# A change to a kernel

A Trainium2 kernel in raw Bass. Each change is traced through the code before it is run; then its result is given, and at the end why.

## The inputs

From the reference program:

~~~python
D_MODEL = 1024
BATCH = 1
SEQ = 256
DEPTH = 1
DN_HEADS = 8
DN_HEAD_DIM = 128
DN_WIDTH = DN_HEADS * DN_HEAD_DIM
DN_CONV = 4
DN_CHUNK = 64
MOBA_HEADS = 8
MOBA_HEAD_DIM = 128
MOBA_WIDTH = MOBA_HEADS * MOBA_HEAD_DIM
MOBA_BLOCK = 256
MOBA_TOPK = 3
MOBA_QCHUNK = 16
REL_BUCKETS = 32
REL_MAX_DIST = 2048
N_BRANCH = 2
SPLITS = (3 * DN_WIDTH, DN_WIDTH, DN_HEADS, DN_HEADS, 3 * MOBA_WIDTH, MOBA_WIDTH, N_BRANCH * D_MODEL)
D_IN_PROJ = sum(SPLITS)
NORM_EPS = 1e-6
NEG_INF = -1e30
kernel_name = 'hybrid_deltanet_moba_block'
_drawn_inputs = setup_inputs
def setup_inputs(seed: int = 0) -> dict:
    key = jax.random.key(seed)
    ks = jax.random.split(key, 12)
    f32 = jnp.float32
    x = jax.random.normal(ks[0], (BATCH, SEQ, D_MODEL), f32)
    norm_pre_w = 1.0 + 0.1 * jax.random.normal(ks[1], (D_MODEL,), f32)
    w_in = jax.random.normal(ks[2], (D_MODEL, D_IN_PROJ), f32) * D_MODEL ** -0.5
    b_gate = 0.1 * jax.random.normal(ks[3], (N_BRANCH * D_MODEL,), f32)
    conv_w = jax.random.normal(ks[4], (DN_CONV, 3 * DN_WIDTH), f32) * DN_CONV ** -0.5
    dn_a_log = jnp.log(jax.random.uniform(ks[5], (DN_HEADS,), f32, minval=1.0, maxval=16.0))
    dt = jnp.exp(jax.random.uniform(ks[6], (DN_HEADS,), f32, minval=math.log(1e-3), maxval=math.log(1e-1)))
    dn_dt_bias = dt + jnp.log(-jnp.expm1(-dt))
    dn_onorm_w = 1.0 + 0.1 * jax.random.normal(ks[7], (DN_HEAD_DIM,), f32)
    rel_bias = 0.5 * jax.random.normal(ks[8], (REL_BUCKETS, MOBA_HEADS), f32)
    w_branch = jax.random.normal(ks[9], (N_BRANCH, DN_WIDTH, D_MODEL), f32) * DN_WIDTH ** -0.5
    w_out = jax.random.normal(ks[10], (D_MODEL, D_MODEL), f32) * D_MODEL ** -0.5
    norm_post_w = 1.0 + 0.1 * jax.random.normal(ks[11], (D_MODEL,), f32)
    return {'x': x, 'norm_pre_w': norm_pre_w, 'w_in': w_in, 'b_gate': b_gate, 'conv_w': conv_w,
            'dn_a_log': dn_a_log, 'dn_dt_bias': dn_dt_bias, 'dn_onorm_w': dn_onorm_w,
            'rel_bias': rel_bias, 'w_branch': w_branch, 'w_out': w_out, 'norm_post_w': norm_post_w}
def setup_inputs(seed=0):
    import zlib
    import numpy as np
    out = dict(_drawn_inputs(seed))
    spreads = {}
    factors = {}
    for name, (base, spread) in spreads.items():
        noise = np.random.default_rng([zlib.crc32(name.encode()), seed]).standard_normal(out[name].shape)
        drawn = base * np.exp(spread * noise) if base else spread * noise
        out[name] = __import__('jax').numpy.asarray(drawn.astype(out[name].dtype))
    for name, factor in factors.items():
        out[name] = (out[name] * factor).astype(out[name].dtype)
    return out
~~~

## The kernel

This version passes the check below. Parts that the changes do not touch are left out, as marked.

~~~python
from contextlib import ExitStack
import numpy as np
import concourse.bass as bass
from concourse import mybir
F32 = mybir.dt.float32
F32R = mybir.dt.float32r
ALU = mybir.AluOpType
ACT = mybir.ActivationFunctionType
AX_X = mybir.AxisListType.X
P = 128
HALF = P // 2
D = 1024
SEQ = 256
NC = SEQ // P
KT = D // P
HEADS = 8
EPS = 1e-6
NEG_INF = -1e30
BUCKETS, MAX_DIST = 32, 2048
SCALE = float(P) ** -0.5
CONV = 4
BLK = 32
NBLK = P // BLK
SLOTS = 4
LEAD = 2
WARM = 7
FIRST = "KVKKVKKVKKVKVVVV"
K_TILES = [n for n, kind in enumerate(FIRST) if kind == "K"]
V_TILES = [n for n, kind in enumerate(FIRST) if kind == "V"]
EARLY = 12
GATES_A = len(FIRST)
HEAD0 = GATES_A + EARLY
PER_HEAD = 6
GATES_B = HEAD0 + HEADS * PER_HEAD
BRANCH0 = GATES_B + 2 * KT - EARLY
OUT0 = BRANCH0 + 2 * KT
TILES = OUT0 + KT
A0, A_STRIDE = 3 * HEAD0, 3 * PER_HEAD
U0, W0, UW_STRIDE = 99, 111, 16
TOKENS = {10: 0, 16: 1, 19: 2, 24: 3, 27: 4, 32: 5, 35: 6, 40: 7}
SIM = {28: 0, 29: 1, 30: 2, 31: 3, 36: 4, 37: 5, 43: 6, 44: 7}
E0 = 26
PAIRS = BLK // 2
STEPS = 18
SUB_AT = [58, 59, 59, 61, 62, 64, 65, 67, 68, 70, 73, 73, 74, 76, 77, 79, 81, 82]
COL_Q, COL_K, COL_V, COL_ZA = 0, D, 2 * D, 3 * D
COL_BD = 4 * D
COL_B = COL_BD + 2 * HEADS
HEAD_COLS = [COL_Q, COL_V, COL_B + D, COL_B, COL_ZA, COL_B + 3 * D]
COL_VB = COL_B + 2 * D
COL_GATE = COL_B + 4 * D
R_GATE, R_PRE, R_ON, ROWS = CONV * 24, CONV * 24 + 16, CONV * 24 + 24, CONV * 24 + 25
C_ID, C_ONE, C_TRI, C_ALL = (P * i for i in range(4))
BIAS_W = 384
def shape_constants():
    i = np.arange(P)
    row, col = i[:, None], i[None, :]
# ... lines 58 to 70 left out
def build(nc, x, norm_pre_w, w_in, b_gate, conv_w, dn_a_log, dn_dt_bias, dn_onorm_w, rel_bias, w_branch, w_out,
          norm_post_w, consts, onehot, out):
    with ExitStack() as ctx:
        def sb(name, shape, dt=F32):
            return ctx.enter_context(nc.sbuf_tensor(name, shape, dt))
        def sem(name):
            return ctx.enter_context(nc.semaphore(name))
        banks = ctx.enter_context(nc.psum_tensor("banks", [P, 8 * 512], F32))
        bank = [banks[:, 512 * i:512 * i + 512] for i in range(8)]
        bA, bB, bC, bD, bE, bF = bank[2:]
# ... lines 81 to 104 left out
        ssqk = sb("ssqk", [P, NC, HEADS])
# ... lines 106 to 109 left out
        kT_all = sb("kT_all", [P, HEADS, SEQ])
        k0_all = sb("k0_all", [P, HEADS, P])
# ... lines 112 to 126 left out
        junk = sb("junk", [P, 512])
# ... lines 128 to 137 left out
        products = sub[:, D + 512:2 * D + 512]
        def two(start):
            return sub[:, start:start + 256].rearrange("p (c n) -> p c n", c=NC)
# ... lines 141 to 153 left out
        bias_rows = nc.dram_tensor("bias_rows", [HEADS, BIAS_W], F32, kind="Internal").ap()
        g_rows = nc.dram_tensor("g_rows", [HEADS, SEQ], F32, kind="Internal").ap()
        m_blocks = nc.dram_tensor("m_blocks", [HEADS * NC, NBLK, BLK, BLK], F32, kind="Internal").ap()
        t_blocks = nc.dram_tensor("t_blocks", [HEADS * NC, NBLK, BLK, BLK], F32, kind="Internal").ap()
        ident = cst[:, C_ID:C_ID + P]
# ... lines 159 to 161 left out
        def tap(k, w, h):
            col = 24 * k + 8 * w + h
            return vec[:, col:col + 1]
        def one(a):
            return a.rearrange("p (a n) -> p a n", a=1)
        def chunks(a):
            return a.rearrange("p (c n) -> p c n", c=NC)
        def lo_done(n):
            return 2 if isinstance(n, int) and n == 0 else n + 3
# ... lines 171 to 178 left out
        s_G_p = sem("s_G_p")
# ... lines 180 to 206 left out
        s_g_out = sem("s_g_out")
        s_gs = sem("s_gs")
        s_grow = sem("s_grow")
        s_gv = sem("s_gv")
        s_gz = sem("s_gz")
        s_hT = sem("s_hT")
        s_h_hi = sem("s_h_hi")
        s_h_lo = sem("s_h_lo")
        s_hi = sem("s_hi")
        s_vn = sem("s_vn")
        s_hot = sem("s_hot")
        s_ident = sem("s_ident")
        s_k0 = sem("s_k0")
        s_kact = sem("s_kact")
        s_ks_p = sem("s_ks_p")
        s_ksq = sem("s_ksq")
        s_kt_p = sem("s_kt_p")
        s_la = sem("s_la")
        s_lo = sem("s_lo")
        s_m2 = sem("s_m2")
        s_m32 = sem("s_m32")
        s_m_hi = sem("s_m_hi")
        s_m_lo = sem("s_m_lo")
        s_mdiag = sem("s_mdiag")
        s_lac = sem("s_lac")
        s_mx = sem("s_mx")
        s_nk = sem("s_nk")
        s_nmx = sem("s_nmx")
        s_o0_p = sem("s_o0_p")
        s_o1_p = sem("s_o1_p")
        s_o_f = sem("s_o_f")
# ... lines 238 to 310 left out
        def _(sp):
# ... lines 312 to 318 left out
            def load(n, t, src):
                if t % 2 == 0 and not (isinstance(n, int) and n < SLOTS):
                    sp.wait_ge(s_lo, n)
                slot = t % SLOTS
                sp.dma_start(raw[:, slot, :].rearrange("p (k n) -> p k n", k=src.shape[1]), src).then_inc(s_raw[slot], 16)
            def w_tile(col):
                return w_in[:, col:col + P].rearrange("(k p) n -> p k n", p=P)
            def first_load(n):
                kind, i = FIRST[n], FIRST[:n].count(FIRST[n])
                if kind == "K":
                    load(n, n, w_tile(COL_K + P * i))
                else:
                    col = COL_VB + 512 * (i // 4)
                    load(n, n, w_in[256 * (i % 4):256 * (i % 4) + 256, col:col + 512].rearrange("(k p) n -> p k n", p=P))
# ... lines 333 to 367 left out
        def _(pool):
# ... lines 369 to 382 left out
            pool.wait_ge(s_hi, 1)
            for half in range(2):
                cols = slice(D // 2 * half, D // 2 * half + D // 2)
                pool.tensor_tensor(w_lo[:, 0, cols], raw[:, 0, cols], w_hi[:, 0, cols].bitcast(F32),
                                   ALU.subtract).then_inc(s_lo, 1)
                pool.wait_ge(s_lo, half + 1)
            pool.memset(T_all[:], 0.0).then_inc(s_T_zero, 1)
            pool.memset(t0, 0.0).then_inc(s_t_init, 1)
            pool.wait_ge(s_t_init, 1)
            for a in range(2):
                pool.memset(sub[HALF * a:HALF * a + HALF, D + a:D + 512:BLK + 2], 1.0).then_inc(s_t_init, 1)
                pool.wait_ge(s_t_init, a + 2)
            pool.wait_ge(s_T_zero, 1)
            def norms(q):
                heads = slice(2 * q, 2 * q + 2)
                pool.wait_ge(s_ksq, 4 * q + 4)
                pool.tensor_scalar(tk[:, 0, :, heads], ssqk[:, :, heads], 0.25, EPS, ALU.mult, ALU.add).then_inc(s_nk, 1)
                pool.wait_ge(s_nk, 2 * q + 1)
                pool.tensor_tensor(tk[:, 1, :, heads], tk[:, 0, :, heads], power[:, 1], ALU.pow).then_inc(s_nk, 1)
                pool.wait_ge(s_nk, 2 * q + 2)
                pool.tensor_tensor(tab[:, 0:2, heads], tk[:, 1, :, heads], gt[:, 11, :, heads], ALU.mult).then_inc(s_sig, 1)
                pool.wait_ge(s_sig, 2 * q + 1)
                pool.tensor_tensor(tab[:, 6, heads], tab[:, 0, heads], tab[:, 8, heads], ALU.mult).then_inc(s_sig, 1)
                pool.wait_ge(s_sig, 2 * q + 2)
            def value_norms(q):
                heads = slice(2 * q, 2 * q + 2)
                pool.tensor_tensor(tab[:, 2:4, heads], tk[:, 0, :, heads], power[:, 0], ALU.pow).then_inc(s_vn, 1)
                pool.wait_ge(s_vn, q + 1)
            def mask_decay(half):
                pool.wait_ge((s_E_in, s_E_in2)[half], 16)
                part = E_all[:, 4 * half:4 * half + 4].rearrange("p h c n -> p (h c) n")
                pool.affine_select(part, part, [[0, 4 * NC], [1, P]], ALU.is_ge, NEG_INF, base=0,
                                   channel_multiplier=-1).then_inc(s_Em, 1)
                pool.wait_ge(s_Em, half + 1)
            def store_blocks(half):
                pool.wait_ge(s_la, 8 * half + 8)
                for b in range(NBLK):
                    part = slice(BLK * b, BLK * b + BLK)
                    pool.dma_start(m_blocks[8 * half:8 * half + 8, b].rearrange("a r n -> r a n"),
                                   la_all[part, 4 * half:4 * half + 4, :, part].rearrange("p h c n -> p (h c) n")
                                   ).then_inc((s_M_out, s_M_out2)[half], 16)
            def load_blocks(half):
                pool.wait_ge((s_M_out, s_M_out2)[half], 16 * NBLK)
                for a in range(2):
                    lane = HALF * a + BLK * half
                    pool.dma_start(m0[lane:lane + BLK, :], m_blocks[8 * half:8 * half + 8].rearrange(
                        "a b r n -> (a b) (r n)")).then_inc((s_M_in, s_M_in2)[half], 16)
# ... lines 430 to 487 left out
            def q_norm(g):
                pool.wait_ge(s_qsq, 2 * g + 2)
                pool.tensor_scalar(rnq[:, g % 2, :], ssq[:], 4 * EPS, EPS * P, ALU.add, ALU.mult).then_inc(s_rnq, 1)
                pool.wait_ge(s_rnq, g + 1)
            def o_norm(g):
                pool.wait_ge(s_so, 2 * g + 2)
                pool.tensor_tensor(so[:, 2:4], so[:, 0:2], rnq[:, g % 2, :], ALU.add).then_inc(s_f, 1)
                pool.wait_ge(s_f, 2 * g + 1)
                pool.tensor_tensor(so[:, 6:8], so[:, 2:4], tiny[:, 8:10], ALU.pow).then_inc(s_f, 1)
                pool.wait_ge(s_f, 2 * g + 2)
            def compact(g):
                if g >= 2:
                    pool.wait_ge(s_x_p, 2 * g - 2)
                la = la_all[:, g]
                pool.tensor_copy(lac[:, g % 2, 0, :].rearrange("p (b c x) -> p b c x", b=2, c=NC),
                                 la.rearrange("p c (b x) -> p b c x", b=2)[:, :, :, BLK:HALF]).then_inc(s_lac, 1)
                pool.tensor_copy(lac[:, g % 2, 1, :].rearrange("p (c x) -> p c x", c=NC), la[:, :, HALF:]).then_inc(s_lac, 1)
                pool.wait_ge(s_lac, 2 * g + 2)
# ... lines 506 to 529 left out
        def _(sa):
            ac = nc.scalar.activation
            def split_hi(n, t, turn):
                sa.wait_ge(s_raw[t % SLOTS], 16 * turn)
                if not (isinstance(n, int) and n < SLOTS):
                    sa.wait_ge(s_tile, n - SLOTS + 1)
                nc.scalar.copy(w_hi[:, t % SLOTS, :], raw[:, t % SLOTS, :]).then_inc(s_hi, 1)
            sa.wait_ge(s_x_in[0], 16)
            ac(flat_bias[:, 0:D], xin[:, 0, :], ACT.Square, scale=D ** -0.5, accum_out=tiny[:, 0:1]).then_inc(s_pre_sq[0], 1)
            sa.wait_ge(s_x_in[1], 16)
            ac(flat_bias[:, D:D + D // 2], xin[:, 1, 0:D // 2], ACT.Square, scale=D ** -0.5,
               accum_out=tiny[:, 1:2]).then_inc(s_pre_sq[1], 1)
            sa.wait_ge(s_pre_r, 4)
            ac(xn[:, 0, 0:D // 2], xin[:, 0, 0:D // 2], ACT.Copy, scale=tiny[:, 2:3]).then_inc(s_pre_x[0], 1)
# ... lines 544 to 550 left out
            sa.wait_ge(s_bd_w, 16)
            nc.scalar.copy(wbd2[:, :, 0:2 * HEADS], wbd[:]).then_inc(s_bd_hi, 1)
            def gates(S):
                if S == 7:
                    sa.wait_ge(s_bd, 1)
                    ac(gt[:, 0], bd[:, :, 0:HEADS], ACT.Tanh, scale=0.5).then_inc(s_ga, 1)
                    sa.wait_ge(s_gv, 2)
                    ac(gt[:, 2], gt[:, 1], ACT.Abs).then_inc(s_ga, 1)
                    sa.wait_ge(s_ga, 2)
                    ac(gt[:, 3], gt[:, 2], ACT.Exp, scale=-1.0).then_inc(s_ga, 1)
                    sa.wait_ge(s_small, 32)
                    ac(tiny[:, 16:24], alog[:], ACT.Exp).then_inc(s_ga, 1)
                    sa.wait_ge(s_gs, 1)
                    ac(gt[:, 5], gt[:, 4], ACT.Ln).then_inc(s_ga, 1)
                elif S == 13:
                    sa.wait_ge(s_gc, 3)
                    ac(tab[:, 7, :], tab[:, 5, :], ACT.Exp).then_inc(s_tab, 1)
                    ac(tab[:, 8, :], gt[:, 9, 0], ACT.Exp).then_inc(s_tab, 1)
            def decay(i):
                h, c = i // NC, i % NC
                sa.wait_ge(s_Em, h // 4 + 1)
                ac(E_all[:, h, c, :], E_all[:, h, c, :], ACT.Exp, bias=ng[:, c, h:h + 1]).then_inc(s_E, 1)
            def key_front(j, s):
                a = j % 2
                if s == 0:
                    sa.wait_ge(s_tile, K_TILES[j] + 1)
                    if j >= 2:
                        sa.wait_ge(s_kact, j - 1)
                    ac(acc[:, a, :], bank[a][:, 0:SEQ], ACT.Copy, scale=tap(CONV - 1, 1, j)).then_inc(s_tap0, 1)
                elif s == 2:
                    sa.wait_ge(s_tap, 3 * j + 3)
                    ac(tacc[:, a, :], acc[:, a, :], ACT.Tanh, scale=0.5).then_inc(s_tanh, 1)
            def key_tokens(j):
                sa.wait_ge(s_kt_p, j + 1)
                ps = bD[:, 0:256]
                for c in range(NC):
                    if j or c:
                        sa.wait_ge(s_ksq, 2 * j + c)
                    ac(junk[:, 0:P], ps[:, P * c:P * c + P], ACT.Square,
                       accum_out=ssqk[:, c, j:j + 1]).then_inc(s_ksq, 1)
                nc.scalar.copy(k0_all[:, j, :], ps[:, 0:P]).then_inc(s_k0, 1)
            def value_front(i):
                group, c = i // NC, i % NC
                if c == 0:
                    sa.wait_ge(s_vg_p, group + 1)
                else:
                    sa.wait_ge(s_tile, V_TILES[4 * group + 3] + 1)
                nc.scalar.copy(vtok_all[:, c, 512 * group:512 * group + 512],
                               ((bE, bF), (bB, bE))[group][c]).then_inc(s_vtok, 1)
            def gate_front(g):
                n = GATES_A + g if g < EARLY else GATES_B + g - EARLY
                sa.wait_ge(s_tile, n + 1)
                if g >= EARLY:
                    sa.wait_ge(s_A, g - EARLY + 1)
                ac((th_a[:, g, :] if g < KT else th_b[:, g - KT, :]), bank[n % 2][:, 0:SEQ], ACT.Tanh, scale=0.5,
                   bias=vec_half[:, R_GATE + g:R_GATE + g + 1]).then_inc(s_gate_th, 1)
            def front(h, s):
# ... lines 608 to 615 left out
                if t < 2:
                    if t == 0:
                        sa.wait_ge(s_kact, HEADS)
                        if h:
                            sa.wait_ge(s_act, h)
                    ac(acc[:, t, :], ps, ACT.Copy, scale=tap(CONV - 1, 2 * t, h)).then_inc(s_tap0, 1)
                elif t < 4:
                    if t == 2 and h:
                        sa.wait_ge(s_sc_p, h)
                    nc.scalar.copy(bT[:, t - 2, :], ps).then_inc(s_bT, 1)
                else:
                    if h:
                        sa.wait_ge(s_gz, 2 * (h - 1) + t - 3)
                    ac(tz[:, t - 4, :], ps, ACT.Tanh, scale=0.5).then_inc(s_tz, 1)
            def stage_a(g, s):
                vb = vb2[:, g % 2]
                if s == 12:
                    sa.wait_ge(s_v_p, g + 1)
                    sa.wait_ge(s_vn, HEADS // 2)
                    if g >= 2:
                        sa.wait_ge(s_r1, g - 1)
                    for c in range(NC):
                        ac(vb[:, c, :], bA[:, P * c:P * c + P], ACT.Copy, scale=tab[:, 2 + c, g:g + 1]).then_inc(s_vb, 1)
                    sa.wait_ge(s_q_p, g + 1)
                    if g:
                        sa.wait_ge(s_rnq, g)
                    for c in range(NC):
                        if g or c:
                            sa.wait_ge(s_qsq, 2 * g + c)
                        ac(junk[:, P:2 * P], bB[:, P * c:P * c + P], ACT.Square,
                           accum_out=ssq[:, c:c + 1]).then_inc(s_qsq, 1)
                elif s == 17:
                    sa.wait_ge(s_nmx, g + 1)
                    ac(sc[:, 0:256], sc[:, 0:256], ACT.Exp, bias=mx[:, 2:3], accum_out=mx[:, 4:5]).then_inc(s_pexp, 1)
                    ac(sc[:, 256:384], sc[:, 256:384], ACT.Exp, bias=mx[:, 3:4],
                       accum_out=mx[:, 5:6]).then_inc(s_pexp, 1)
                elif s == 19:
                    sa.wait_ge(s_rsum, g + 1)
                    ac(sc[:, 0:256], sc[:, 0:256], ACT.Copy, scale=mx[:, 6:7]).then_inc(s_pn, 1)
                    ac(sc[:, 256:384], sc[:, 256:384], ACT.Copy, scale=mx[:, 7:8]).then_inc(s_pn, 1)
                elif s == 22:
                    sa.wait_ge(s_pt_p, g + 1)
                    nc.scalar.copy(pt[:], bB[:, 0:BIAS_W]).then_inc(s_pt, 1)
                elif s == 26:
                    sa.wait_ge(s_yb32, g + 1)
                    nc.scalar.copy(y_hi[:, 1, g:g + 1, :], one(y32[:, 1, :])).then_inc(s_yhi_b, 1)
            def stage_w(g, s):
                if s == 1:
                    sa.wait_ge(s_v0_p, g + 1)
                    ac(v0d, bE[:, 0:P], ACT.Copy, scale=tab[:, 6, g:g + 1]).then_inc(s_v0, 1)
                    ac(v0, bE[:, 0:P], ACT.Copy, scale=tab[:, 0, g:g + 1]).then_inc(s_v0, 1)
                elif s == 3:
                    sa.wait_ge(s_s1_p, g + 1)
                    nc.scalar.copy(s1, bE[:, 0:P]).then_inc(s_s1, 1)
                elif s == 4:
                    sa.wait_ge(s_oo, 2 * g + 1)
                    if g:
                        sa.wait_ge(s_so, 2 * g)
                    ac(junk[:, 256:384], oo[:, 0, :], ACT.Square, scale=P ** -0.5, accum_out=so[:, 0:1]).then_inc(s_so, 1)
                elif s == 5:
                    sa.wait_ge(s_qs_p, g + 1)
                    ac(qs, bF[:, P:2 * P], ACT.Copy, scale=tab[:, 7, g:g + 1]).then_inc(s_qs, 1)
                elif s == 8:
                    sa.wait_ge(s_v1_p, g + 1)
                    ac(v1, bE[:, 0:P], ACT.Copy, scale=tab[:, 1, g:g + 1]).then_inc(s_v1, 1)
                elif s == 11:
                    sa.wait_ge(s_oo, 2 * g + 2)
                    sa.wait_ge(s_so, 2 * g + 1)
                    ac(junk[:, 256:384], oo[:, 1, :], ACT.Square, scale=P ** -0.5,
                       accum_out=so[:, 1:2]).then_inc(s_so, 1)
                elif s == 13:
                    sa.wait_ge(s_f, 2 * g + 2)
                    for c in range(NC):
                        ac(on[:, c, :], oo[:, c, :], ACT.Copy, scale=so[:, 6 + c:7 + c]).then_inc(s_on, 1)
                elif s == 15:
                    sa.wait_ge(s_ya32, g + 1)
                    nc.scalar.copy(y_hi[:, 0, g:g + 1, :], one(y32[:, 0, :])).then_inc(s_yhi_a, 1)
# ... lines 693 to 734 left out
        def _(ve):
            v = nc.vector
            def split_lo(n, t):
                ve.wait_ge(s_hi, n + 1)
                if not (isinstance(n, int) and n < SLOTS):
                    ve.wait_ge(s_tile, n - SLOTS + 1)
                cols = slice(0, D)
                v.tensor_tensor(w_lo[:, t % SLOTS, cols], raw[:, t % SLOTS, cols],
                                w_hi[:, t % SLOTS, cols].bitcast(F32), ALU.subtract).then_inc(s_lo, 1)
# ... lines 744 to 755 left out
            def first_lo(n, half, signal):
                cols = slice(D // 2 * half, D // 2 * half + D // 2)
                ve.wait_ge(s_hi, n + 1)
                v.tensor_tensor(w_lo[:, n, cols], raw[:, n, cols], w_hi[:, n, cols].bitcast(F32),
                                ALU.subtract).then_inc(signal, 1)
# ... lines 761 to 772 left out
            def gates(S):
                if S == 5:
                    ve.wait_ge(s_bd_m, 1)
                    v.tensor_copy(bd_T, bA[0:4 * HEADS, 0:SEQ]).then_inc(s_bd_t, 1)
                elif S == 7:
                    ve.wait_ge(s_bd_p, 1)
                    sums = bA[:, 256:256 + 4 * NC * HEADS].rearrange("p (c n) -> p c n", c=NC)
                    v.tensor_copy(bd_lo[:], sums[:, :, 2 * HEADS:]).then_inc(s_bd_c, 1)
                    ve.wait_ge(s_bd_c, 1)
                    v.tensor_tensor(bd[:], sums[:, :, 0:2 * HEADS], bd_lo[:], ALU.add).then_inc(s_bd, 1)
                    ve.wait_ge(s_bd, 1)
                    ve.wait_ge(s_small, 32)
                    for c in range(NC):
                        v.tensor_tensor(gt[:, 1, c], bd[:, c, HEADS:], dtb[:], ALU.add).then_inc(s_gv, 1)
                    ve.wait_ge(s_bias_p, 1)
                    v.tensor_copy(brow, bC[0:HEADS, 0:BIAS_W]).then_inc(s_brow, 1)
                elif S == 9:
                    ve.wait_ge(s_ga, 5)
                    ve.wait_ge(s_gs, 7)
                    for c in range(NC):
                        v.tensor_tensor(gt[:, 5, c], gt[:, 5, c], tiny[:, 24:32], ALU.mult).then_inc(s_gv, 1)
                    ve.wait_ge(s_gs, 9)
                    ve.wait_ge(s_gv, 4)
                    v.tensor_tensor(tab[:, 9:11, :], gt[:, 5], gt[:, 7], ALU.add).then_inc(s_g, 2)
                elif S == 12:
                    ve.wait_ge(s_gc_p, 1)
                    v.tensor_copy(grow[:], bB[0:HEADS, 0:SEQ]).then_inc(s_grow, 1)
                    v.tensor_copy(tab[:, 4:6, :], bA[:, 0:16].rearrange("p (c n) -> p c n", c=NC)).then_inc(s_gc, 1)
                    ve.wait_ge(s_gc, 1)
                    v.tensor_tensor(gt[:, 9, 0], bA[:, 16:24], tab[:, 4, :], ALU.subtract).then_inc(s_gc, 1)
                    v.tensor_scalar(ng[:], tab[:, 4:6, :], -1.0, None, ALU.mult).then_inc(s_gc, 1)
            def conv(ps, a, w, h, base, taps):
                for i in taps:
                    if i > 1:
                        ve.wait_ge(s_tap, base + i - 1)
                    v.scalar_tensor_tensor(out=acc[:, a, i:], in0=ps[:, 0:SEQ - i], scalar=tap(CONV - 1 - i, w, h),
                                           in1=acc[:, a, i:], op0=ALU.mult, op1=ALU.add).then_inc(s_tap, 1)
            def key_front(j, s):
                a = j % 2
                if s == 0:
                    ve.wait_ge(s_tap0, j + 1)
                    conv(bank[a], a, 1, j, 3 * j, (1, 2))
                elif s == 1:
                    conv(bank[a], a, 1, j, 3 * j, (3,))
                elif s == 3:
                    ve.wait_ge(s_tanh, j + 1)
                    v.scalar_tensor_tensor(out=kT_all[:, j, :], in0=tacc[:, a, :], scalar=1.0, in1=acc[:, a, :],
                                           op0=ALU.add, op1=ALU.mult).then_inc(s_kact, 1)
            def similarity(j):
                if j % 2 == 0:
                    ve.wait_ge(s_sig, j + 1)
                ve.wait_ge(s_E, 2 * j + 2)
                ve.wait_ge(s_G_p, j + 1)
                for c in range(NC):
                    ps = (bA, bC)[j % 2][:, P * c:P * c + P]
                    v.scalar_tensor_tensor(out=la_all[:, j, c, :], in0=ps, scalar=tab[:, c, j:j + 1],
                                           in1=E_all[:, j, c, :], op0=ALU.mult, op1=ALU.mult).then_inc(s_la, 1)
            def blocks(start, size):
                return sub[:, start:start + 2 * 528].rearrange("p (b x) -> p b x", b=2)[:, :, 0:size]
            def substitution(i):
                if i == 0:
                    ve.wait_ge(s_M_in, 32)
                    ve.wait_ge(s_M_in2, 32)
                    ve.wait_ge(s_t_init, 3)
                    v.memset(m0[:, 0:D:BLK + 1], 0.0).then_inc(s_mdiag, 1)
                    ve.wait_ge(s_mdiag, 1)
                    pairs = blocks(32, 448).rearrange("p b (q r k) -> p b q r k", r=2, k=BLK)
                    above = blocks(34, 462).rearrange("p b (q x) -> p b q x", x=66)[:, :, :, 0:1]
                    share = products[:, 0:2 * 7 * 16].rearrange("p (b q k) -> p b q k", b=2, k=16)
                    v.tensor_tensor(share, pairs[:, :, :, 1, 0:16], above.to_broadcast([P, 2, 7, 16]),
# ... lines 843 to 865 left out
            def front(h, s):
# ... lines 867 to 880 left out
                elif t >= 4 and s % 3 == 0:
                    ve.wait_ge(s_tz, 2 * h + t - 3)
                    v.scalar_tensor_tensor(out=(gza[:, h % 2, :] if t == 4 else gzb[:]), in0=tz[:, t - 4, :], scalar=1.0,
                                           in1=ps[:, 0:SEQ], op0=ALU.add, op1=ALU.mult).then_inc(s_gz, 1)
            def stage_a(g, s):
                at = at2[:, g % 2]
                if s == 14:
                    ve.wait_ge(s_A_p, g + 1)
                    if g >= 2:
                        ve.wait_ge(s_o1_p, g - 1)
                    v.tensor_tensor(at, chunks(bA[:, 0:256]), E_all[:, g], ALU.mult).then_inc(s_A, 1)
                elif s == 15:
                    ve.wait_ge(s_sc_p, g + 1)
                    if g == 0:
                        ve.wait_ge(s_bias, 16)
                    if g:
                        ve.wait_ge(s_pt_p, g)
                    v.scalar_tensor_tensor(out=sc[:, 0:256], in0=bC[:, 0:256], scalar=SCALE, in1=bias[:, g, SEQ - 1::-1],
                                           op0=ALU.mult, op1=ALU.add).then_inc(s_sc, 1)
                    v.scalar_tensor_tensor(out=sc[:, 256:384], in0=bC[:, 256:384], scalar=SCALE, in1=bias[:, g, P - 1::-1],
                                           op0=ALU.mult, op1=ALU.add).then_inc(s_sc, 1)
                    ve.wait_ge(s_sc, 2 * g + 1)
                    v.tensor_reduce(mx[:, 0:1], sc[:, 0:256], AX_X, ALU.max).then_inc(s_mx, 1)
                    ve.wait_ge(s_sc, 2 * g + 2)
                    v.tensor_reduce(mx[:, 1:2], sc[:, 256:384], AX_X, ALU.max).then_inc(s_mx, 1)
                    ve.wait_ge(s_mx, 2 * g + 2)
                    v.tensor_scalar(mx[:, 2:4], mx[:, 0:2], -1.0, None, ALU.mult).then_inc(s_nmx, 1)
                elif s == 18:
                    ve.wait_ge(s_pexp, 2 * g + 2)
                    v.reciprocal(mx[:, 6:8], mx[:, 4:6]).then_inc(s_rsum, 1)
                elif s == 25:
                    ve.wait_ge(s_pv_p, g + 1)
                    ve.wait_ge(s_gz, 2 * g + 2)
                    if g:
                        ve.wait_ge(s_ylo_b, g)
                    v.scalar_tensor_tensor(out=y32[:, 1, :], in0=bA[:, 0:SEQ], scalar=0.5, in1=gzb[:],
                                           op0=ALU.mult, op1=ALU.mult).then_inc(s_yb32, 1)
                elif s == 27:
                    ve.wait_ge(s_yhi_b, g + 1)
                    v.tensor_tensor(y_lo[:, 1, g:g + 1, :], one(y32[:, 1, :]),
                                    y_hi[:, 1, g:g + 1, :].bitcast(F32), ALU.subtract).then_inc(s_ylo_b, 1)
            def stage_u(g, s):
                U, T = u2[g % 2], T_all[:, g]
                if s == 0:
                    if g == 0:
                        ve.wait_ge(s_T_in, 16 * NBLK)
                    if g >= 2:
                        ve.wait_ge(s_v1_p, g - 1)
                    v.transpose(U.rearrange("p c n -> p (c n)"), T.rearrange("p c n -> p (c n)")).then_inc(s_turned, 1)
                elif s == 2:
                    ve.wait_ge(s_x_p, 2 * g + 1)
                    if g:
                        ve.wait_ge(s_d_p, 2 * g)
                    by_block = xl[:, 0, :].rearrange("p (b c j) -> p b c j", b=2, c=NC)
                    for b in range(2):
                        v.tensor_copy(by_block[HALF * b + BLK:HALF * b + HALF, :, 0, :],
                                      bD[HALF * b:HALF * b + BLK, 0:HALF].rearrange("p (b j) -> p b j", b=2)).then_inc(s_x, 1)
                    v.tensor_copy(by_block[:, :, 1, :], bD[:, HALF:P].rearrange("p (b j) -> p b j", b=2)).then_inc(s_x, 1)
                elif s == 5:
                    ve.wait_ge(s_d_p, 2 * g + 1)
                    ve.wait_ge(s_turned, g + 1)
                    for b in range(2):
                        for c in range(NC):
                            lane, col = HALF * b + BLK * c, P + HALF * c + BLK * b
                            v.tensor_copy(U[HALF * b:HALF * b + BLK, c, HALF * b + BLK:HALF * b + HALF],
                                          bD[lane:lane + BLK, col:col + BLK]).then_inc(s_u, 1)
                    ve.wait_ge(s_u, 6 * g + 2)
                    for c in range(NC):
                        v.transpose(T_all[BLK:2 * BLK, g, c, 0:BLK], U[0:BLK, c, BLK:2 * BLK]).then_inc(s_u12, 1)
                elif s == 8:
                    ve.wait_ge(s_x_p, 2 * g + 2)
                    for c in range(NC):
                        v.tensor_copy(xl[HALF:, 1, HALF * c:HALF * c + HALF],
                                      bD[HALF * c:HALF * c + HALF, 2 * P + HALF * c:2 * P + HALF * c + HALF]).then_inc(s_x, 1)
                elif s == 11:
                    ve.wait_ge(s_d_p, 2 * g + 2)
                    for c in range(NC):
                        v.tensor_copy(U[0:HALF, c, HALF:],
                                      bD[HALF * c:HALF * c + HALF, 3 * P + HALF * c:3 * P + HALF * c + HALF]).then_inc(s_u, 1)
            def stage_w(g, s):
                if s == 3:
                    ve.wait_ge(s_o0_p, g + 1)
                    v.tensor_copy(oo[:, 0, :], bF[:, 0:P]).then_inc(s_oo, 1)
                elif s == 5:
                    ve.wait_ge(s_ks_p, g + 1)
                    ve.wait_ge(s_vb, 2 * g + 2)
                    v.scalar_tensor_tensor(out=r1, in0=bE[:, 0:P], scalar=tab[:, 7, g:g + 1], in1=vb2[:, g % 2, 1, :],
                                           op0=ALU.mult, op1=ALU.add).then_inc(s_r1, 1)
                elif s == 10:
                    ve.wait_ge(s_o1_p, g + 1)
                    ve.wait_ge(s_qs, g + 1)
                    v.tensor_tensor(oo[:, 1, :], bF[:, 0:P], qs, ALU.add).then_inc(s_oo, 1)
                elif s == 14:
                    ve.wait_ge(s_ot_p, g + 1)
                    if g:
                        ve.wait_ge(s_ylo_a, g)
                    ve.wait_ge(s_gz, 2 * g + 1)
                    v.scalar_tensor_tensor(out=y32[:, 0, :], in0=bF[:, 0:SEQ], scalar=won[:], in1=gza[:, g % 2, :],
                                           op0=ALU.mult, op1=ALU.mult).then_inc(s_ya32, 1)
                elif s == 16:
                    ve.wait_ge(s_yhi_a, g + 1)
                    v.tensor_tensor(y_lo[:, 0, g:g + 1, :], one(y32[:, 0, :]),
                                    y_hi[:, 0, g:g + 1, :].bitcast(F32), ALU.subtract).then_inc(s_ylo_a, 1)
            for S in range(3 * BRANCH0):
                n, part = S // 3, S % 3
                gates(S)
                for j in range(HEADS):
                    key_front(j, S - 3 * K_TILES[j] - 3)
                if S in SIM:
                    similarity(SIM[S])
                for g in range(HEADS):
                    stage_w(g, S - W0 - UW_STRIDE * g)
                    stage_u(g, S - U0 - UW_STRIDE * g)
                    stage_a(g, S - A0 - A_STRIDE * g)
                    if 3 <= S - A0 - A_STRIDE * g < 3 + A_STRIDE:
                        front(g, S - A0 - A_STRIDE * g)
                for i in range(STEPS):
                    if SUB_AT[i] == S:
                        substitution(i)
                if part == 2:
                    split_lo(n + LEAD, n + LEAD)
            ve.sem_inc(s_m32, 1)
            ve.sem_inc(s_m2, 2)
            with ve.Fori(0, KT // 2) as i:
                for t in range(4):
# ... lines 1006 to 1035 left out
        def _(pe):
# ... lines 1037 to 1039 left out
            for n in range(WARM):
                if n == WARM - 1:
                    pe.wait_ge(s_rows, 64)
                    pe.wait_ge(s_ident, 16)
                    tp(bank[7][:, 0:ROWS], rows[0:ROWS, :], ident[0:ROWS, 0:ROWS]).then_inc(s_vec_p, 1)
                mm(bank[6][:, 0:SEQ], acc[:, 0, 0:P], acc[:, 0, :], start=True, stop=True)
            def turn(c, k):
                block = tp(x_T[k][:, P * c:P * c + P], xn[:, c, P * k:P * k + P], ident)
                if c == 1:
                    block.then_inc(s_hT, 1)
# ... lines 1050 to 1062 left out
            def gates(S):
                if S == 4:
                    pe.wait_ge(s_bd_s, 1)
                    pe.wait_ge(s_h_lo, KT)
                    for k in range(KT):
                        for h_part in (h_hi, h_lo):
                            last = mm(bA[0:4 * HEADS, 0:SEQ], wbd2[:, k, :], h_part[:, k, :],
                                      start=k == 0 and h_part is h_hi, stop=k == KT - 1 and h_part is h_lo)
                    last.then_inc(s_bd_m, 1)
                elif S == 6:
                    pe.wait_ge(s_bd_t, 1)
                    for c in range(NC):
                        last = tp(bA[:, 256 + 4 * HEADS * c:256 + 4 * HEADS * (c + 1)], bd_T[:, P * c:P * c + P],
                                  ident[0:4 * HEADS, 0:4 * HEADS])
                    last.then_inc(s_bd_p, 1)
                elif S == 12:
                    pe.wait_ge(s_g, 2)
                    pe.wait_ge(s_brow, 1)
                    pe.wait_ge(s_cst, 16)
                    for c in range(NC):
                        mm(bB[0:HEADS, P * c:P * c + P], tab[:, 9 + c, :], tri, start=True, stop=True)
                    mm(bA[:, 0:16], tri, tab[:, 9:11, :], start=True, stop=True)
                    mm(bA[:, 16:32], ones, tab[:, 9:11, :], start=True, stop=True).then_inc(s_gc_p, 1)
            def first_tile():
# ... lines 1087 to 1090 left out
                for i, which in enumerate(order):
# ... lines 1092 to 1106 left out
                    last = mm(ps, (w_lo if which[1] == "l" else w_hi)[:, 0, P * k:P * k + P],
                              (h_lo if which[0] == "l" else h_hi)[:, k, :], start=i == 0, stop=i == 23)
                last.then_inc(s_tile, 1)
            def third(n, t, part, right_hi, right_lo, out_bank=None):
                ps = bank[t % 2 if out_bank is None else out_bank][:, 0:SEQ]
# ... lines 1112 to 1120 left out
                if part == 2:
                    last.then_inc(s_tile, 1)
            def value_third(n, part):
                i, slot = V_TILES.index(n), n % SLOTS
# ... lines 1125 to 1129 left out
                for kk in range(2):
                    for c in range(NC):
# ... lines 1132 to 1137 left out
                        if q == 3 and kk == 1 and part == 2 and c == 0:
                            last.then_inc(s_vg_p, 1)
                if part == 2:
                    last.then_inc(s_tile, 1)
            def bank_free(n):
                if n < GATES_A:
# ... lines 1144 to 1160 left out
                        pe.wait_ge(s_tap, 24 + 6 * h + 3 * (t - 1))
                    else:
                        pe.wait_ge(s_bT, 2 * h + t - 3)
                else:
                    g = n - GATES_B
                    if g < 2:
                        pe.wait_ge(s_gz, 2 * (HEADS - 1) + g + 1)
                    else:
                        pe.wait_ge(s_gate_th, EARLY + g - 1)
            def key_tokens(j):
                pe.wait_ge(s_kact, j + 1)
                if j:
                    pe.wait_ge(s_k0, j)
                else:
                    pe.wait_ge(s_h_lo, KT)
                for c in range(NC):
                    last = tp(bD[:, P * c:P * c + P], kT_all[:, j, P * c:P * c + P], ident)
                last.then_inc(s_kt_p, 1)
            def similarity(j):
                if j >= 2:
                    pe.wait_ge(s_la, 2 * (j - 1))
                else:
                    pe.wait_ge(s_gc, 3)
                for c in range(NC):
                    k = kT_all[:, j, P * c:P * c + P]
                    last = mm((bA, bC)[j % 2][:, P * c:P * c + P], k, k, start=True, stop=True)
                last.then_inc(s_G_p, 1)
            def stage_a(g, s):
                p = g % 2
                q_T, v_T = act[:, p, 0, :], act[:, p, 1, :]
                if s == 11:
                    pe.wait_ge(s_act, g + 1)
                    if g:
                        pe.wait_ge(s_yb32, g)
                        pe.wait_ge(s_pt, g)
                    else:
                        pe.wait_ge(s_la, 2 * HEADS)
                        pe.wait_ge(s_vtok, 4)
                    for c in range(NC):
                        last = tp(bA[:, P * c:P * c + P], v_T[:, P * c:P * c + P], ident)
                    last.then_inc(s_v_p, 1)
                    for c in range(NC):
                        last = tp(bB[:, P * c:P * c + P], q_T[:, P * c:P * c + P], ident)
                    last.then_inc(s_q_p, 1)
                elif s == 13:
                    pe.wait_ge(s_vb, 2 * g + 2)
                    for c in range(NC):
                        last = mm(bA[:, P * c:P * c + P], kT_all[:, g, P * c:P * c + P],
                                  q_T[:, P * c:P * c + P], start=True, stop=True)
                    last.then_inc(s_A_p, 1)
                elif s == 14:
                    pe.wait_ge(s_bT, 2 * g + 2)
                    if g:
                        pe.wait_ge(s_sc, 2 * g)
                    mm(bC[:, 0:256], bT[:, 1, P:2 * P], bT[:, 0, :], start=True, stop=True)
                    mm(bC[:, 256:384], bT[:, 1, 0:P], bT[:, 0, 0:P], start=True, stop=True).then_inc(s_sc_p, 1)
                elif s == 21:
                    pe.wait_ge(s_pn, 2 * g + 2)
                    pe.wait_ge(s_qsq, 2 * g + 2)
                    tp(bB[:, 0:P], sc[:, 256:384], ident)
                    tp(bB[:, P:2 * P], sc[:, 0:P], ident)
                    tp(bB[:, 2 * P:3 * P], sc[:, P:2 * P], ident).then_inc(s_pt_p, 1)
                elif s == 24:
                    pe.wait_ge(s_pt, g + 1)
                    pe.wait_ge(s_A, g + 1)
                    mm(bA[:, 0:256], vtok_all[:, 0, P * g:P * g + P], pt[:, 0:256], start=True, stop=False,
                       skip_group_check=True)
                    mm(bA[:, P:2 * P], vtok_all[:, 1, P * g:P * g + P], pt[:, 256:384], start=False, stop=True,
                       skip_group_check=True).then_inc(s_pv_p, 1)
            def stage_u(g, s):
                U, T = u2[g % 2], T_all[:, g]
                if s == 1:
                    pe.wait_ge(s_lac, 2 * g + 2)
                    pe.wait_ge(s_turned, g + 1)
                    if g:
                        pe.wait_ge(s_u, 6 * g)
                    else:
                        pe.wait_ge(s_k0, HEADS)
                    mm(bD[:, 0:P], lac[:, g % 2, 0, :],
                       T.rearrange("p c (b x) -> p c b x", b=2)[:, :, :, 0:BLK], start=True, stop=True).then_inc(s_x_p, 1)
                elif s == 4:
                    pe.wait_ge(s_x, 5 * g + 3)
                    mm(bD[:, P:2 * P], xl[:, 0, :], U.rearrange("p c (b x) -> p c b x", b=2)[:, :, :, BLK:HALF],
                       start=True, stop=True).then_inc(s_d_p, 1)
                elif s == 7:
                    pe.wait_ge(s_u12, 2 * g + 2)
                    mm(bD[:, 2 * P:3 * P], lac[:, g % 2, 1, :], T[:, :, 0:HALF], start=True, stop=True).then_inc(s_x_p, 1)
                elif s == 10:
                    pe.wait_ge(s_x, 5 * g + 5)
                    pe.wait_ge(s_u, 6 * g + 4)
                    mm(bD[:, 3 * P:4 * P], xl[:, 1, :], U[:, :, HALF:], start=True, stop=True).then_inc(s_d_p, 1)
            def stage_w(g, s):
                U, at, vb, p = u2[g % 2], at2[:, g % 2], vb2[:, g % 2], g % 2
                if s == 0:
                    pe.wait_ge(s_u, 6 * g + 6)
                    pe.wait_ge(s_vb, 2 * g + 2)
                    if g == 0:
                        pe.wait_ge(s_vtok, 4)
                    mm(bE[:, 0:P], U[:, 0, :], vb[:, 0, :], start=True, stop=True).then_inc(s_v0_p, 1)
                elif s == 2:
                    pe.wait_ge(s_v0, 2 * g + 2)
                    mm(bE[:, 0:P], k0_all[:, g, :], v0d, start=True, stop=True).then_inc(s_s1_p, 1)
                    pe.wait_ge(s_A, g + 1)
                    if g:
                        pe.wait_ge(s_ya32, g)
                    mm(bF[:, 0:P], at[:, 0, :], v0, start=True, stop=True).then_inc(s_o0_p, 1)
                elif s == 4:
                    pe.wait_ge(s_s1, g + 1)
                    mm(bE[:, 0:P], kT_all[:, g, P:2 * P], s1, start=True, stop=True).then_inc(s_ks_p, 1)
                    pe.wait_ge(s_oo, 2 * g + 1)
                    mm(bF[:, P:2 * P], act[:, p, 0, P:2 * P], s1, start=True, stop=True).then_inc(s_qs_p, 1)
                elif s == 7:
                    pe.wait_ge(s_r1, g + 1)
                    mm(bE[:, 0:P], U[:, 1, :], r1, start=True, stop=True).then_inc(s_v1_p, 1)
                elif s == 9:
                    pe.wait_ge(s_v1, g + 1)
                    pe.wait_ge(s_qs, g + 1)
                    mm(bF[:, 0:P], at[:, 1, :], v1, start=True, stop=True).then_inc(s_o1_p, 1)
                elif s == 14:
                    pe.wait_ge(s_on, 2 * g + 2)
                    pe.wait_ge(s_oo, 2 * g + 2)
                    for c in range(NC):
                        last = tp(bF[:, P * c:P * c + P], on[:, c, :], ident)
                    last.then_inc(s_ot_p, 1)
# ... lines 1285 to 1313 left out
            def out_products(k, c, e):
                for m, w in ((m_hi, w_hi), (m_hi, w_lo), (m_lo, w_hi)):
                    last = mm(bank[2 + 2 * c + e], m[:, k, P * c:P * c + P],
                              w[:, (OUT0 + k) % SLOTS, 512 * e:512 * e + 512],
                              start=k == 0 and m is m_hi and w is w_hi, stop=k == KT - 1 and m is m_lo)
                return last
# ... lines 1320 to 1338 left out
_INS = ['x', 'norm_pre_w', 'w_in', 'b_gate', 'conv_w', 'dn_a_log', 'dn_dt_bias', 'dn_onorm_w', 'rel_bias',
        'w_branch', 'w_out', 'norm_post_w']
def kernel(**inputs):
# ... lines 1342 to 1346 left out
    for name, a in [(n, np.ascontiguousarray(inputs[n])) for n in _INS] + [("consts", consts), ("onehot", onehot)]:
        arrays[f"in_{name}_dram"] = a
        args.append(nc.dram_tensor(f"in_{name}_dram", a.shape, mybir.dt.from_np(a.dtype), kind="ExternalInput").ap())
    args.append(nc.dram_tensor("out_0_dram", (1, SEQ, D), F32, kind="ExternalOutput").ap())
# ... lines 1351 to 1354 left out
~~~

## The check

Each version is built for the chip and then run in the instruction-level simulator with its race detector on. The run must end, and the outputs must be finite and agree with the reference within bounds. A version can fail by a data race, a semaphore race, a deadlock, NaN or inf, wrong values, a read of memory that it has not written, or a refusal by the build. The simulator fills memory that was never written with NaN and refuses most reads of bytes that still belong to an earlier tile. The race detector takes semaphore waits and drains, with what follows from them, as order. Queue order serves between TensorE's matmuls and transposes, except in the row-tile case below; on another engine it does not order a compute instruction's write after an earlier compute instruction's read, whatever the distance. It also counts as data races, when nothing orders them, two engines on one PSUM bank and 32-partition quadrant, reads included; two matmuls from different row tiles of one tiling mode into one bank and quadrant; and two Pool instructions in which different Q7 cores both read or both write the same 16 partitions, the cores being counted from each operand's start partition. A wait on an engine's compute instruction covers its earlier compute instructions. Most reads of SBUF or PSUM bytes last written under another tensor's name are refused, padding included.

## Change 1, to the kernel above

~~~diff
--- before.py
+++ after.py
@@ -38,7 +38,9 @@
 A0, A_STRIDE = 3 * HEAD0, 3 * PER_HEAD
 U0, W0, UW_STRIDE = 99, 111, 16
 TOKENS = {10: 0, 16: 1, 19: 2, 24: 3, 27: 4, 32: 5, 35: 6, 40: 7}
-SIM = {28: 0, 29: 1, 30: 2, 31: 3, 36: 4, 37: 5, 43: 6, 44: 7}
+SIM = {14: 0, 16: 1, 19: 2, 24: 3, 29: 4, 32: 5, 35: 6, 40: 7}
+DIAGONAL = {15: 0, 17: 1, 20: 2, 25: 3, 30: 4, 33: 5, 36: 6, 41: 7}
+DECAYED = {28: 0, 29: 1, 30: 2, 31: 3, 36: 4, 37: 5, 44: 6, 45: 7}
 E0 = 26
 PAIRS = BLK // 2
 STEPS = 18
@@ -219,6 +221,7 @@
         s_k0 = sem("s_k0")
         s_kact = sem("s_kact")
         s_ks_p = sem("s_ks_p")
+        s_kdiag = sem("s_kdiag")
         s_ksq = sem("s_ksq")
         s_kt_p = sem("s_kt_p")
         s_la = sem("s_la")
@@ -395,7 +398,8 @@
             pool.wait_ge(s_T_zero, 1)
             def norms(q):
                 heads = slice(2 * q, 2 * q + 2)
-                pool.wait_ge(s_ksq, 4 * q + 4)
+                pool.wait_ge(s_ksq, 2 * q + 2)
+                pool.wait_ge(s_kdiag, 2 * q + 2)
                 pool.tensor_scalar(tk[:, 0, :, heads], ssqk[:, :, heads], 0.25, EPS, ALU.mult, ALU.add).then_inc(s_nk, 1)
                 pool.wait_ge(s_nk, 2 * q + 1)
                 pool.tensor_tensor(tk[:, 1, :, heads], tk[:, 0, :, heads], power[:, 1], ALU.pow).then_inc(s_nk, 1)
@@ -582,13 +586,10 @@
                     ac(tacc[:, a, :], acc[:, a, :], ACT.Tanh, scale=0.5).then_inc(s_tanh, 1)
             def key_tokens(j):
                 sa.wait_ge(s_kt_p, j + 1)
-                ps = bD[:, 0:256]
-                for c in range(NC):
-                    if j or c:
-                        sa.wait_ge(s_ksq, 2 * j + c)
-                    ac(junk[:, 0:P], ps[:, P * c:P * c + P], ACT.Square,
-                       accum_out=ssqk[:, c, j:j + 1]).then_inc(s_ksq, 1)
-                nc.scalar.copy(k0_all[:, j, :], ps[:, 0:P]).then_inc(s_k0, 1)
+                if j:
+                    sa.wait_ge(s_ksq, j)
+                ac(junk[:, 0:P], bD[:, 0:P], ACT.Square, accum_out=ssqk[:, 0, j:j + 1]).then_inc(s_ksq, 1)
+                nc.scalar.copy(k0_all[:, j, :], bD[:, 0:P]).then_inc(s_k0, 1)
             def value_front(i):
                 group, c = i // NC, i % NC
                 if c == 0:
@@ -818,13 +819,20 @@
                     ve.wait_ge(s_tanh, j + 1)
                     v.scalar_tensor_tensor(out=kT_all[:, j, :], in0=tacc[:, a, :], scalar=1.0, in1=acc[:, a, :],
                                            op0=ALU.add, op1=ALU.mult).then_inc(s_kact, 1)
+            def diagonal(j):
+                ve.wait_ge(s_G_p, j + 1)
+                if j:
+                    ve.wait_ge(s_kdiag, j)
+                ps = (bA, bC)[j // 2 % 2][:, 256 * (j % 2) + P:256 * (j % 2) + 2 * P]
+                v.tensor_tensor_reduce(products[:, 0:P], ps, ident, 1.0, 0.0, ALU.mult, ALU.add,
+                                       ssqk[:, 1, j:j + 1]).then_inc(s_kdiag, 1)
             def similarity(j):
                 if j % 2 == 0:
                     ve.wait_ge(s_sig, j + 1)
                 ve.wait_ge(s_E, 2 * j + 2)
                 ve.wait_ge(s_G_p, j + 1)
                 for c in range(NC):
-                    ps = (bA, bC)[j % 2][:, P * c:P * c + P]
+                    ps = (bA, bC)[j // 2 % 2][:, 256 * (j % 2) + P * c:256 * (j % 2) + P * c + P]
                     v.scalar_tensor_tensor(out=la_all[:, j, c, :], in0=ps, scalar=tab[:, c, j:j + 1],
                                            in1=E_all[:, j, c, :], op0=ALU.mult, op1=ALU.mult).then_inc(s_la, 1)
             def blocks(start, size):
@@ -986,8 +994,10 @@
                 gates(S)
                 for j in range(HEADS):
                     key_front(j, S - 3 * K_TILES[j] - 3)
-                if S in SIM:
-                    similarity(SIM[S])
+                if S in DIAGONAL:
+                    diagonal(DIAGONAL[S])
+                if S in DECAYED:
+                    similarity(DECAYED[S])
                 for g in range(HEADS):
                     stage_w(g, S - W0 - UW_STRIDE * g)
                     stage_u(g, S - U0 - UW_STRIDE * g)
@@ -1173,17 +1183,16 @@
                     pe.wait_ge(s_k0, j)
                 else:
                     pe.wait_ge(s_h_lo, KT)
-                for c in range(NC):
-                    last = tp(bD[:, P * c:P * c + P], kT_all[:, j, P * c:P * c + P], ident)
-                last.then_inc(s_kt_p, 1)
+                tp(bD[:, 0:P], kT_all[:, j, 0:P], ident).then_inc(s_kt_p, 1)
             def similarity(j):
-                if j >= 2:
-                    pe.wait_ge(s_la, 2 * (j - 1))
+                pe.wait_ge(s_kact, j + 1)
+                if j >= 4:
+                    pe.wait_ge(s_la, 2 * (j - 3))
                 else:
                     pe.wait_ge(s_gc, 3)
                 for c in range(NC):
-                    k = kT_all[:, j, P * c:P * c + P]
-                    last = mm((bA, bC)[j % 2][:, P * c:P * c + P], k, k, start=True, stop=True)
+                    k, col = kT_all[:, j, P * c:P * c + P], 256 * (j % 2) + P * c
+                    last = mm((bA, bC)[j // 2 % 2][:, col:col + P], k, k, start=True, stop=True)
                 last.then_inc(s_G_p, 1)
             def stage_a(g, s):
                 p = g % 2
~~~

### Trace

1. The diff, hunk by hunk.
- Tables: `SIM` moves the PE similarities to slots 14, 16, 19, 24, 29, 32, 35, 40. `DIAGONAL` and `DECAYED` are new slots for VectorE.
- `s_kdiag`: one new semaphore.
- Pool `norms`: waits on `s_ksq` 2q+2 and `s_kdiag` 2q+2 in place of `s_ksq` 4q+4.
- ScalarE `key_tokens`: squares only chunk 0, one `s_ksq` per head. It copies `k0_all` as before.
- VectorE `diagonal`: a new `tensor_tensor_reduce` from PSUM and `ident` into `products[:, 0:P]` and `ssqk[:, 1, j]`.
- VectorE `similarity`: bank `(bA, bC)[j // 2 % 2]`, columns `256 * (j % 2)`.
- VectorE loop: calls at the new slots.
- PE `key_tokens`: transposes chunk 0 only into `bD[:, 0:P]`.
- PE `similarity`: waits `s_kact` j+1, then `s_la` 2(j-3) for j >= 4 or `s_gc` 3, and writes the new columns.

2. The layout by hand: heads 0 and 1 share bA (columns 0-255 and 256-511), 2 and 3 share bC, 4 and 5 share bA again, 6 and 7 share bC. Each head's two 128-column products fit its half, and 512 fp32 is exactly one bank. Columns are disjoint, so no value is overwritten by the partner head. A partner's `start=True` clears bits, not data, and nothing here accumulates across matmuls; values survive.

3. Is the diagonal the right number? `mm(..., k, k)` with k being channels by tokens gives tokens by tokens, whose diagonal is each token's sum of squares. `diagonal` reads columns 256(j%2)+128 to +256, which is chunk 1, and puts the sum in `ssqk[:, 1, j]`. That is what the removed chunk-1 `Square` produced.

4. Counts and removed waits. `s_ksq` now reaches j+1 after head j; norms(0) needs 2 and norms(3) needs 8, which are heads 1 and 7. `s_kdiag` gives the same counts. ScalarE's `s_ksq` j keeps successive writes to `junk` ordered. PE `key_tokens(j)` waits `s_k0` j, and that copy comes after the Square on ScalarE, so bD is released. These counts agree.

5. Can a cycle arise? `K_TILES` is 0, 2, 3, 5, 6, 8, 9, 11, and `s_kact` j+1 is produced at VectorE slot 3*K_TILES[j]+6: 6, 12, 15, 21, 24, 30, 33, 39. PE similarity at 14, 16, 19, 24, 29, 32, 35, 40 comes later each time. PE similarity(4) at 29 needs `s_la` 2, from VectorE slot 28; similarity(7) at 40 needs 8, from slot 31. VectorE similarity(6) at 44 needs norms(3), hence diagonal(7) at 41. No cycle shows in these lines.

6. Operands of `diagonal`: one PSUM input and one SBUF input on VectorE stay within the one-PSUM-input limit. `products` columns are written by this instruction, with `s_kdiag` j before the next. `ident` comes from the constants; VectorE already depends by `s_gc` and `s_G_p` on PE work that waited `s_ident`. The builder's handling of the positional arguments is not visible.

7. Bank sharing: two PE writes and VectorE reads now meet in one bank. Question: is PE similarity(1), slot 16, ordered after VectorE diagonal(0), slot 15? Both use all four quadrants of bA: the matmul writes columns 256-511, the reduce reads columns 128-255. The Trainium skill states that accesses of two engines to one bank and quadrant collide even at disjoint columns.

8. The waits before that write: `pe.wait_ge(s_kact, j + 1)` is 2, supplied by VectorE at slot 12, three slots before the diagonal. `pe.wait_ge(s_gc, 3)` is supplied at slot 12 also. Neither names `s_kdiag`; only Pool and VectorE wait on it in the diff.

9. Could other PE waits before slot 16 reach past diagonal(0)? `key_tokens(1)` at slot 16 waits `s_kact` 2 and `s_k0` 1, the latter from ScalarE's head 0, which needs nothing from the diagonal. Weights for tile 5 need `lo_done(5)` = 8, tile 5's `split_lo`, issued at VectorE slot 3*3+2 = 11; the split that follows the diagonal is tile 7's at slot 17. Bodies of `bank_free` and `third` are partly left out; bank 1's earlier key head is 1, whose taps end at VectorE slot 10. No printed line orders the pair. The diagonal waits only for `s_G_p` 1, so it can read while similarity(1) writes.

10. A second pair: VectorE similarity(1), slot 29, reads bA columns 256-511, and PE similarity(4), slot 29, writes bA columns 0-255. PE waits `s_la` 2*(4-3) = 2, which is head 0 only; head 1's reads give 3 and 4. Its `s_kact` 5 came at slot 24. Unordered as well. In the old layout alternate heads had separate banks, and `2 * (j - 1)` released the whole bank.

11. Other pairs. Similarity(3) at 24 waits `s_kact` 4 from slot 21, after diagonal(2) at slot 20; that wait covers it. Similarity(5) at 32 waits `s_kact` 6 from slot 30, where `key_front` precedes diagonal(4), and `s_la` 4 from slot 29; it does not cover diagonal(4). Similarity(6) waits `s_la` 6, head 2, while head 3's read of bC at slot 31 is uncovered by it. Similarity(7) waits `s_kact` 8 from slot 39, past diagonal(6) at 36.

12. Weighing: arithmetic, counts and progress hold up. Reuse is tracked by column range, yet two heads share one physical bank. The first exposed pair is PE similarity(1) against VectorE diagonal(0) in bA, with similarity(4) against head 1's decayed read next. The forecast is a data race reported as a PSUM bank conflict; only a wait hidden in the left-out parts could cover the pairs, and it would have to cover several.

Verdict before the run: it fails with a data race (chance of passing: 6 in 100).

### Result

The version failed with a data race.

~~~text
PsumBankConflict: PSUM bank conflict (core 0): DVE READ(banks) and the earlier PE WRITE(banks) both use PSUM bank 2, partitions 0-31, and nothing orders them: the earlier instruction is PE instruction #157 and engine DVE is only synchronized with PE instructions through #142.
Prior Instruction I-2966 :  PE Matmult out=[dt.float32@banks_set+1408:[[4096, 128], [1, 128]]] in=[dt.float32@kT_all_set+384:[[2048, 128], [1, 128]], dt.float32@kT_all_set+384:[[2048, 128], [1, 128]]] start_tensor_calc=True stop_tensor_calc=True tile_size=(128, 128) tile_position=(0, 0)  update:S[s_G_p]++1
Current Instruction I-1597 : DVE TENSOR_TENSOR_REDUCE wait:S[s_G_p]>=1 out=[dt.float32@sub_set+1536:[[2560, 128], [1, 128]], dt.float32@ssqk_set+8:[[16, 128], [1, 1]]] in=[dt.float32@banks_set+1152:[[4096, 128], [1, 128]], dt.float32@cst_set:[[384, 128], [1, 128]], 0, 1] isa_opcode=174 verify=True op_name=TENSOR_TENSOR_REDUCE rd1_en=True subdim=0 shape=CustomDveShape.TTSS imm2=0.0 row=1 perf_max=0 stateful=False 
~~~

## Trying a fix

Steps 7 to 9 found this: PE #157 writes offset 1408, head 1's second product in bA, while the reduce at 1152 waits only `s_G_p` 1. Odd heads need `s_kdiag` j; steps 10 and 11's pairs need `s_la` 4 and 8, both previous heads read.

~~~diff
--- before.py
+++ after.py
@@ -1187,6 +1187,8 @@
             def similarity(j):
                 pe.wait_ge(s_kact, j + 1)
+                if j % 2:
+                    pe.wait_ge(s_kdiag, j)
                 if j >= 4:
-                    pe.wait_ge(s_la, 2 * (j - 3))
+                    pe.wait_ge(s_la, 4 * (j // 2 - 1))
                 else:
                     pe.wait_ge(s_gc, 3)
~~~

Odd heads now follow the partner's diagonal, issued in an earlier slot; heads 4 and 6 follow both decayed reads of their bank. The later decayed reads follow a diagonal that waited for the partner's product. The tightest wait is head 4 at slot 29 for VectorE's slot 29, which rests on Pool norms and ScalarE decay in left-out loops, so a deadlock is possible but unlikely. Another use of `sub` under `products` could also surface. Chance of passing: 80 in 100.

The patched version passed the check.

The patched version passed, so the added waits supply the missing order and cure the fault without a deadlock; it was not run on a chip. Not all are needed. "Odd heads need `s_kdiag` j" is true of heads 1 and 5; `s_kact` 4 and 8 already cover 3 and 7. "`s_la` 4 and 8" is true of 4: `s_kact` 7 already places head 6 after head 3's read.

## Why change 1 failed

The check counts an unordered pair of two engines on one bank and 32-partition quadrant as a data race, and the PSUM skill page gives the rule. Before the change, heads alternated banks by `j % 2`, and `s_la` at `2 * (j - 1)` released the bank's previous head. A chip is harmed when the accesses overlap: that page reports PSUM_COLLISION, with mostly wrong data for colliding readers.

The trace in hindsight. Steps 7 to 9 decided it. Step 9 partly rested on the unseen parts of `bank_free` and `third`; the result confirms that nothing there orders the pair.

Step 6 is false in "depends by `s_gc`": VectorE increments `s_gc` itself, and its wait on PE is `s_gc_p`. Step 11's "head 3's read of bC at slot 31 is uncovered by it" holds for `s_la` 6 alone, but the exposure that it implies is false: similarity(6) also waits `s_kact` 7, from slot 33, after that read.

Step 10's second pair, head 4 against head 1's read, is not in the message; the patched version orders it with `s_la` 4. The message shows that the reduce was built, closing step 6's doubt about the builder.

To carry over. When a change packs two tiles into one PSUM bank and the same 32-partition quadrants, recheck every wait by bank and quadrant: an access to either half must be ordered against every other engine's accesses to both halves, reads included.
